# A change to a kernel

A Trainium2 kernel in Tile. Each change is traced through the code before it is run; then its result is given, and at the end why.

## The inputs

From the reference program:

~~~python
D_MODEL = 1024
BATCH = 1
SEQ = 512
DEPTH = 2
HEAD_DIM = 64
EPS = 1e-6
LRU_WIDTH = D_MODEL // 2
LRU_BLOCKS = 8
LRU_BLOCK = LRU_WIDTH // LRU_BLOCKS
LRU_CONV = 4
LRU_C = 8.0
SB_HEADS = 8
SB_WIDTH = SB_HEADS * HEAD_DIM
Q_BLOCK = 128
N_EVEN_SPLITS = 5
SWA_HEADS = D_MODEL // HEAD_DIM
SWA_KV_HEADS = 4
SWA_GROUP = SWA_HEADS // SWA_KV_HEADS
WINDOW = 128
D_FF = 2816
FFN_CONV = 3
N_EVEN = (DEPTH + 1) // 2
N_ODD = DEPTH // 2
kernel_name = "hybrid_rglru_stickbreak_swasink_convffn"
_drawn_inputs = setup_inputs
def setup_inputs(seed: int = 0) -> dict:
    key = jax.random.key(seed)
    ks = iter(jax.random.split(key, 40))
    def nrm(shape, scale):
        return jax.random.normal(next(ks), shape, jnp.float32) * scale
    d = D_MODEL
    u = jax.random.uniform(next(ks), (N_EVEN, LRU_WIDTH), jnp.float32, minval=0.9, maxval=0.999)
    a0 = u ** (1.0 / LRU_C)
    lam = jnp.log(a0) - jnp.log1p(-a0)
    return {
        "x": nrm((BATCH, SEQ, d), 1.0),
        "c": nrm((BATCH, d), 1.0),
        "ada_w": nrm((DEPTH, d, 6 * d), 0.5 * d ** -0.5),
        "ada_b": nrm((DEPTH, 6 * d), 0.02),
        "norm_mix_g": 1.0 + nrm((DEPTH, d), 0.02),
        "norm_ffn_g": 1.0 + nrm((DEPTH, d), 0.02),
        "ev_w_in": nrm((N_EVEN, d, N_EVEN_SPLITS * LRU_WIDTH), d ** -0.5),
        "ev_conv_w": nrm((N_EVEN, LRU_CONV, LRU_WIDTH), LRU_CONV ** -0.5),
        "ev_conv_b": nrm((N_EVEN, LRU_WIDTH), 0.02),
        "ev_wa": nrm((N_EVEN, LRU_BLOCKS, LRU_BLOCK, LRU_BLOCK), LRU_BLOCK ** -0.5),
        "ev_ba": nrm((N_EVEN, LRU_WIDTH), 0.02),
        "ev_wx": nrm((N_EVEN, LRU_BLOCKS, LRU_BLOCK, LRU_BLOCK), LRU_BLOCK ** -0.5),
        "ev_bx": nrm((N_EVEN, LRU_WIDTH), 0.02),
        "ev_lam": lam,
        "ev_qn_g": 1.0 + nrm((N_EVEN, HEAD_DIM), 0.02),
        "ev_kn_g": 1.0 + nrm((N_EVEN, HEAD_DIM), 0.02),
        "ev_w_out": nrm((N_EVEN, LRU_WIDTH + SB_WIDTH, d), (LRU_WIDTH + SB_WIDTH) ** -0.5),
        "od_w_in": nrm((N_ODD, d, (SWA_HEADS + 2 * SWA_KV_HEADS) * HEAD_DIM), d ** -0.5),
        "od_qn_g": 1.0 + nrm((N_ODD, HEAD_DIM), 0.02),
        "od_kn_g": 1.0 + nrm((N_ODD, HEAD_DIM), 0.02),
        "od_sinks": nrm((N_ODD, SWA_HEADS), 1.0),
        "od_w_out": nrm((N_ODD, SWA_HEADS * HEAD_DIM, d), (SWA_HEADS * HEAD_DIM) ** -0.5),
        "ffn_w_gate": nrm((DEPTH, d, D_FF), d ** -0.5),
        "ffn_w_up": nrm((DEPTH, d, D_FF), d ** -0.5),
        "ffn_conv_w": nrm((DEPTH, FFN_CONV, D_FF), FFN_CONV ** -0.5),
        "ffn_conv_b": nrm((DEPTH, D_FF), 0.02),
        "ffn_w_down": nrm((DEPTH, D_FF, d), D_FF ** -0.5),
    }
def setup_inputs(seed=0):
    import zlib
    import numpy as np
    out = dict(_drawn_inputs(seed))
    spreads = {}
    factors = {'norm_mix_g': 8.0,
     'norm_ffn_g': 6.561,
     'ev_conv_b': 3.915,
     'ev_ba': 8.0,
     'ev_bx': 8.0,
     'ev_qn_g': 8.0,
     'ev_kn_g': 8.0,
     'od_qn_g': 8.0,
     'od_kn_g': 8.0,
     'od_sinks': 64.0,
     'ffn_conv_b': 8.0}
    for name, (base, spread) in spreads.items():
        noise = np.random.default_rng([zlib.crc32(name.encode()), seed]).standard_normal(out[name].shape)
        drawn = base * np.exp(spread * noise) if base else spread * noise
        out[name] = __import__('jax').numpy.asarray(drawn.astype(out[name].dtype))
    for name, factor in factors.items():
        out[name] = (out[name] * factor).astype(out[name].dtype)
    return out
~~~

## The kernel

This version passes the check below. Parts that the changes do not touch are left out, as marked.

~~~python
from contextlib import ExitStack
import numpy as np
import concourse.bass as bass
import concourse.tile as tile
from concourse import mybir
from concourse._compat import with_exitstack
F32 = mybir.dt.float32
F32R = mybir.dt.float32r
BF16 = mybir.dt.bfloat16
AF = mybir.ActivationFunctionType
ALU = mybir.AluOpType
P = 128
S = 512
D = 1024
KC = D // P
# ... lines 16 to 24 stand in the diff
_COLS = {}
_n = 0
# ... lines 27 to 34 left out
NCOLS = _n
UNITS = {}
# ... lines 37 to 45 stand in the diff
NUNITS = _u
L0_OUT_STEPS = (5, 6, 8, 9)
L1_Q_STEPS = (1, 3, 5, 7)
L1_OUT_STEPS = (11, 13, 15, 17)
ADA_STEPS = (0, 1, 2, 1, 1)
# ... lines 51 to 57 stand in the diff
    wpool = ctx.enter_context(tc.tile_pool(name="wpool", bufs=4))
    work = ctx.enter_context(tc.tile_pool(name="work", bufs=2))
    pmm = ctx.enter_context(tc.tile_pool(name="pmm", bufs=4, space=bass.MemoryType.PSUM))
    paux = ctx.enter_context(tc.tile_pool(name="paux", bufs=8 - 4, space=bass.MemoryType.PSUM))
    def mm_bank(name):
        return pmm.tile([P, 512], F32, tag="mm", name=name)
    def aux_bank(name):
        return paux.tile([P, 512], F32, tag="aux", name=name)
    def bank(sel, name):
        return aux_bank(name) if sel else mm_bank(name)
    def raw_tile(name):
        return wpool.tile([P, 1024], F32, tag="raw", name=name, bufs=3)
    def pin(i):
        return tc.keep_in_program_order(i)
# ... lines 72 to 77 left out
    hh, hl = h_tiles("h0")
# ... lines 79 to 107 left out
        A.activation(dst, tv, AF.Sqrt, bias=epst)
        V.reciprocal(dst, dst)
    def head_spread(b, d, c):
        e = work.tile([P, NB, P], F32, tag="sq", name=f"e_{c}")
        ev = e.rearrange("p t (i k) -> p t i k", i=2)
        src = d[:, :, c, 0:2].unsqueeze(3).to_broadcast([P, NB, 2, 64])
        A.activation(ev, src, AF.Copy)
        for t in range(NB):
            PE.matmul(b[:, t * P:(t + 1) * P], e[:, t], ident, start=True, stop=True)
    def C(name, i=0, w=1):
# ... lines 118 to 140 stand in the diff
        for i, key in enumerate(keys):
            pending.remove(key)
            spare[key] = prep(key, into=[t[:, i] for t in tiles])
    def prefetch(ahead, pin=lambda i: i):
        while pending and len(ready) < ahead:
            key = pending.pop(0)
            ready[key] = prep(key, None, pin)
    def take(key, ahead=3, pin=lambda i: i):
        if key in spare:
            return spare.pop(key)
        prefetch(1, pin)
        r = ready.pop(key)
# ... lines 153 to 159 stand in the diff
    def copy(on_act, dst, src):
        if on_act:
            A.activation(dst, src, AF.Copy)
        else:
            V.tensor_copy(dst, src)
    def mm3(out, whi, wlo, rhi, rlo, first, last):
        PE.matmul(out, whi, rhi, start=first, stop=False)
        PE.matmul(out, whi, rlo, start=False, stop=False)
        return PE.matmul(out, wlo, rhi, start=False, stop=last)
    ada = const.tile([P, 2, 48], F32, name="ada")
    gs = const.tile([P, 4, KC], F32, name="gs")
    ada_q = [(l, s, m) for l in range(2) for s in (1, 0, 2, 4, 3, 5) for m in range(8)][16:]
    def ada_load(l, s, m):
        t = wpool.tile([P, 1024], F32, tag="adaw", name=f"adaw_{l}_{s}_{m}", bufs=2)
        nc.sync.dma_start(t, adaw[l, s * 8 + m])
        return t
    def ada_col(l, s, m, t):
        return V.tensor_tensor_reduce(
            out=t, in0=t, in1=c_s, scale=1.0, scalar=C(f"ada_b{l}", s * 8 + m),
            op0=ALU.mult, op1=ALU.add, accum_out=ada[:, l, s * 8 + m:s * 8 + m + 1])
    def ada_step(n=1):
        for _ in range(n):
            if ada_q:
                q = ada_q.pop(0)
                t = ada_load(*q)
                with tc.high_priority(offset=-100):
                    pin(ada_col(*q, t))
    def ada_need(l, s):
        while any(q[0] == l and q[1] == s for q in ada_q):
            ada_step()
    def ada_ap(l, s, m, w=1):
        return ada[:, l, s * 8 + m:s * 8 + m + w]
    def make_gs(l, ffn, m=0, w=KC):
# ... lines 193 to 196 left out
    class Norm:
        def __init__(self, l, ffn):
# ... lines 199 to 204 stand in the diff
                return
            s = work.tile([P, S], F32, tag="sq", name=f"sq_{self.tag}_{m}_{sl.start}")
            pin(A.activation(s[:, sl], x[:, m, sl], AF.Square))
            V.tensor_tensor(out=self.acc[:, sl], in0=self.acc[:, sl], in1=s[:, sl], op=ALU.add)
        def rstd(self, sl, parts=None, pin=lambda i: i, b=None):
# ... lines 210 to 219 left out
        def spread(self, pin=lambda i: i):
# ... lines 221 to 224 left out
        def keep(self, b, sl, pin=lambda i: i):
# ... lines 226 to 228 left out
        def chunk(self, m, sl, r=None, pin=lambda i: i, between=lambda: None, then=lambda w: None):
            l, ffn = self.l, self.ffn
            t = work.tile([P, S], F32, tag="ht", name=f"ht_{self.tag}_{m}_{sl.start}")
# ... lines 232 to 234 left out
            sh = ada_ap(l, 3 if ffn else 0, m)
            pin(A.activation(hh[:, m, sl], t[:, sl], AF.Identity, bias=sh))
# ... lines 237 to 242 stand in the diff
                b = self.spread(pin)
                for m in range(KC):
                    self.chunk(m, sl, b)
        def start(self, sl, pin=lambda i: i):
            with tc.high_priority():
                self.rstd(sl, None, pin)
    def preload(func):
        pin(A.activation(dummy, epst, func))
    def proj(bank, w, sl=FULL):
        for k in range(KC):
            ws = slice(k * P, (k + 1) * P)
            mm3(bank[:, sl], w[0][:, ws], w[1][:, ws], hh[:, k, sl], hl[:, k, sl], k == 0, k == KC - 1)
    def add_x(bank, l, s, m, sl):
        V.scalar_tensor_tensor(out=x[:, m, sl], in0=bank[:, sl], scalar=ada_ap(l, s, m), in1=x[:, m, sl],
                               op0=ALU.mult, op1=ALU.add)
# ... lines 258 to 263 stand in the diff
    k2 = [pers.tile([P, 4, S], F32R, name=f"k0_{i}") for i in range(2)]
    kl = [pers.tile([P, 4, S], F32R, name=f"kl0_{i}") for i in range(2)]
# ... lines 266 to 289 left out
    nrm = Norm(0, 0)
# ... lines 291 to 293 left out
        for _ in range(n):
# ... lines 295 to 299 left out
            s = wpool.tile([P, 2, S], F32, tag="whi", name=f"sq0_{m}")
# ... lines 301 to 322 left out
            whi, wlo = (wpool.tile([P, 1024], F32R, tag=n, name=f"{n}_0") for n in ("whi", "wlo"))
            pin(V.tensor_copy(whi, raw))
            return whi, wlo, raw
        whi, wlo, raw = nrm.chunk(0, FULL, rb, pin, first_weights, lambda w:
                                  pin(V.tensor_tensor(out=w[1], in0=w[2], in1=w[0].bitcast(F32), op=ALU.subtract)))
        nrm.keep(rb, FULL, pin)
    def rg_tile(name):
        return pers.tile([P, S], F32, tag="rg", name=name, bufs=8)
    banks = [bank(b >= 4, f"qk{b}") for b in range(8)]
# ... lines 332 to 356 left out
    qlo = keep.tile([P, 4, S], F32R, tag="y0", name="qlo")
    st, done = None, []
    for pair in ((0, 1), (4, 5), (2, 3), (6, 7)):
# ... lines 360 to 362 left out
            s[b] = work.tile([P, S], F32, tag="ht" if b < 4 else "sq", name=f"sqk_{b}", bufs=2)
# ... lines 364 to 374 left out
    for dst, src in ((q2[1][64:128], q2[0][64:128]), (q2[1][0:64], qlo[64:128]), (q2[0][64:128], qlo[0:64])):
        nc.gpsimd.dma_start(dst, src)
    for l in range(2):
        pin(V.scalar_tensor_tensor(out=gg[:, l:l + 1], in0=C(f"qg{l}"), scalar=0.125, in1=C(f"kg{l}"),
                                   op0=ALU.mult, op1=ALU.mult))
    head_columns(rkq, st, 4, "0")
    V.tensor_scalar(out=nrq, in0=rkq, scalar1=-1.0, scalar2=None, op0=ALU.mult)
# ... lines 382 to 384 left out
        kn = work.tile([P, S], F32, tag="ht", name=f"kn_{c}")
        V.scalar_tensor_tensor(out=kn, in0=kraw[c], scalar=gg[:, 0:1], in1=b, op0=ALU.mult, op1=ALU.mult)
        split(k2[0][:, c], kl[0][:, c], kn)
    for k_ in (k2, kl):
        for dst, src in ((k_[1][64:128], k_[0][64:128]), (k_[1][0:64], k_[0][64:128]), (k_[0][64:128], k_[0][0:64])):
# ... lines 390 to 393 left out
    for pair in ((0, 1), (2, 3)):
        r, ig, a, xc, bg, ge = {}, {}, {}, {}, {}, {}
# ... lines 396 to 404 left out
        for c in pair:
            xh, xl = (xcs[:, c % 2, i] for i in range(2))
# ... lines 407 to 414 stand in the diff
                mm3(pb, gwh[:, q * P:(q + 1) * P], gwl[:, q * P:(q + 1) * P], xh, xl, True, True)
# ... lines 416 to 441 left out
    vb = [mm_bank(f"v{t}") for t in range(NB)]
# ... lines 443 to 452 left out
    slots = [wts[0][:, o:o + 1280] for o in (0, 1280, 2560)] + [wts[1][:, 2048 + o:2048 + o + 1280] for o in (0,)]
# ... lines 454 to 507 left out
    def out_m(w, l, m, srch, srcl, sl=FULL, mid=None):
# ... lines 509 to 516 left out
    def out_unit(w, l, u, srch, srcl, sl=FULL, nrm=None):
# ... lines 518 to 521 left out
    def tail(nrm, run, ms, before=lambda: None):
        for m in ms:
            run(m, HALVES[0])
            nrm.square(m, HALVES[0], pin)
        preload(AF.Sqrt)
        before()
        def spread(i):
            pin(i)
            nrm.half(HALVES[0], pin)
        cut = len(ms) // 2
        for m in ms[:cut]:
            last = run(m, HALVES[1])
        pin(last)
        nrm.start(HALVES[0], pin)
        for m in ms[:cut]:
            nrm.square(m, HALVES[1], pin)
        for m in ms[cut:]:
            run(m, HALVES[1], spread if m == ms[-1] else None)
# ... lines 540 to 545 stand in the diff
            out_unit(take(unit(f"l{l}_outB", u)), l, u, srch, srcl, FULL, nrm)
        ws = [take(unit(f"l{l}_outB", u), 1 if u < 3 else 2) for u in (2, 3)]
        tail(nrm, lambda m, sl, mid=None: out_m(ws[m // 2 - 2], l, m, srch, srcl, sl, mid), (4, 5, 6, 7))
        return nrm
    at, ao = 2, 3
# ... lines 551 to 568 left out
    def proj2(pairs, sl):
        for k in range(KC):
# ... lines 571 to 649 stand in the diff
                for s in (1, 2):
                    V.scalar_tensor_tensor(out=t[:, s:], in0=bg[:, :S - s], scalar=C(f"fw{l}", (2 - s) * 22 + f),
                                           in1=t[:, s:], op0=ALU.mult, op1=ALU.add)
                A.activation(t, t, AF.Silu)
                def close():
                    V.scalar_tensor_tensor(out=t, in0=bu, scalar=sign, in1=t, op0=ALU.mult, op1=ALU.mult)
# ... lines 656 to 697 stand in the diff
                        base[0].left += 1
                        base[1].left += 1
                def room(self):
                    n, r = rings[self.tag]
                    return len(r) < n or r[-n].left == 0
# ... lines 703 to 709 stand in the diff
                    if self.t is None and self.base is None:
# ... lines 711 to 726 left out
                def prep(self):
                    if self.w is not None:
                        return
                    self.sum()
                    rings["w"][1].append(Held(self))
                    n = self.width
                    hi, lo = (wpool.tile([P, 1024], F32R, tag=t, name=f"{t}_{self.name}") for t in ("whi", "wlo"))
                    split(hi[:, :n], lo[:, :n], self.t[:, :n])
# ... lines 735 to 761 stand in the diff
                        m = [PE.matmul(out, w[a][:, o:o + P], b[c][:, k], start=slot in "AEF" and k + a + c == 0,
# ... lines 763 to 765 left out
                    if j == 0:
# ... lines 767 to 776 stand in the diff
                        V.tensor_tensor(out=x[:, HI], in0=y[:, LO], in1=s["p5"][:, LO], op=ALU.add)
                    elif slot == "B":
                        V.tensor_tensor(out=y[:, HI], in0=y[:, LO], in1=s["p5"][:, LO], op=ALU.add)
                    elif slot == "C":
                        s["close"] = finish(PAIRS[i] + j, x, y, -1.0)
                    elif slot == "D":
# ... lines 783 to 789 stand in the diff
                    o = slice(k * P, (k + 1) * P)
                    mm3(b, w[0][:, o], w[1][:, o], ah[8 * gi + k], al[8 * gi + k], k == 0, k == 7)
                add_x(b, l, 5, m, FULL)
# ... lines 793 to 798 left out
            def down_rest(w):
                for m in range(4):
                    for k in range(2):
# ... lines 802 to 829 stand in the diff
            order.append((tails[0], lambda w: down_part(1, w), True))
# ... lines 831 to 841 stand in the diff
                        it.load()
                n = 0
# ... lines 844 to 868 stand in the diff
        ada_need(1, 0)
        make_gs(1, 0)
    def kv_start():
        kb = [mm_bank(f"k1_{c}") for c in range(2)]
        vb = [bank(t >= 2, f"v1_{t}") for t in range(NB)]
        kw = [take(unit("l1_k", c), 1, pin) for c in range(2)]
        vw = [take(unit("l1_v", u)) for u in range(2)]
        for sl in HALVES:
# ... lines 877 to 881 left out
            for t in (0, 1) if sl is HALVES[0] else (2, 3):
                ts = slice(t * P, (t + 1) * P)
                for k in range(KC):
                    w, ws = vw[k // 4], slice(k % 4 * 256, (k % 4 + 1) * 256)
                    mm3(vb[t][:, :256], hh[:, k, ts], hl[:, k, ts], w[0][:, ws], w[1][:, ws], k == 0, k == KC - 1)
# ... lines 887 to 895 stand in the diff
    oh, ol = q2
    kh, kl = kept("k1", [P, 4, S])
# ... lines 898 to 902 left out
    s = [work.tile([P, S], F32, tag="sq", name=f"sqk1_{c}", bufs=2) for c in range(2)]
# ... lines 904 to 909 left out
    V.tensor_scalar(out=nsink, in0=C("sinks", 0, 16), scalar1=-1.0, scalar2=None, op0=ALU.mult)
# ... lines 911 to 915 left out
        kn = work.tile([P, S], F32, tag="ht", name=f"kn1_{c}")
        V.scalar_tensor_tensor(out=kn, in0=kraw[:, c], scalar=gg[:, 1:2], in1=b, op0=ALU.mult, op1=ALU.mult)
# ... lines 918 to 938 left out
        ks = slice(256 - nk, 256)
# ... lines 940 to 980 left out
        half, cc = c // 4, c % 4
# ... lines 982 to 985 left out
        s = work.tile([P, S], F32, tag="sq", name=f"sqq1_{c}", bufs=2)
# ... lines 987 to 999 left out
        V.tensor_scalar(out=hs, in0=hs, scalar1=-1.0, scalar2=None, op0=ALU.mult)
# ... lines 1001 to 1005 left out
    for i in range(16 + DO):
# ... lines 1007 to 1014 left out
        if i in L1_OUT_STEPS:
            u = L1_OUT_STEPS.index(i)
            out_unit(take(unit("l1_outA", u)), 1, u, oh[:, 0:4], ol[:, 0:4])
    ada_need(1, 3)
# ... lines 1019 to 1046 stand in the diff
    t = pool.tile([P, 5, 4], F32, name="sp_t")
    m, e, d = (t[:, i] for i in range(3))
    V.tensor_scalar(out=m, in0=lam, scalar1=-1.0, scalar2=0.0, op0=ALU.mult, op1=ALU.max)
    V.tensor_scalar(out=d, in0=lam, scalar1=0.0, scalar2=2.0, op0=ALU.min, op1=ALU.mult)
    V.tensor_tensor(out=d, in0=d, in1=lam, op=ALU.subtract)
# ... lines 1052 to 1054 left out
    V = nc.vector
    m, z, d, z2, s = (t[:, i] for i in range(5))
    V.tensor_scalar(out=d, in0=z, scalar1=2.0, scalar2=None, op0=ALU.add)
    V.reciprocal(d, d)
    V.tensor_tensor(out=z, in0=z, in1=d, op=ALU.mult)
    V.tensor_tensor(out=z2, in0=z, in1=z, op=ALU.mult)
    V.tensor_scalar(out=s, in0=z2, scalar1=1.0 / 17.0, scalar2=None, op0=ALU.mult)
    for k in (15, 13, 11, 9, 7, 5, 3):
        V.scalar_tensor_tensor(out=s, in0=s, scalar=1.0 / k, in1=z2, op0=ALU.add, op1=ALU.mult)
    V.scalar_tensor_tensor(out=s, in0=s, scalar=1.0, in1=z, op0=ALU.add, op1=ALU.mult)
    V.scalar_tensor_tensor(out=s, in0=s, scalar=2.0, in1=m, op0=ALU.mult, op1=ALU.add)
    V.tensor_scalar(out=out[:, 0:4], in0=s, scalar1=8.0, scalar2=None, op0=ALU.mult)
    V.tensor_scalar(out=out[:, 4:8], in0=s, scalar1=-8.0, scalar2=None, op0=ALU.mult)
def _layout(i):
# ... lines 1069 to 1085 left out
    cols = np.concatenate([parts[n] for n in _COLS], axis=1).astype(np.float32)
    xT = np.ascontiguousarray(f["x"][0].T.reshape(KC, P, S).transpose(1, 0, 2))
    adaw = np.ascontiguousarray(f["ada_w"].transpose(0, 2, 1).reshape(2, 48, P, D))
    def mblocks(w):
        k, n = w.shape
        return w.reshape(k // P, P, n // P, P).transpose(2, 1, 0, 3).reshape(n // P, P, k)
# ... lines 1092 to 1099 left out
    gate = np.zeros((4, P, 2, P), np.float32)
# ... lines 1101 to 1104 left out
    u = {
        "l0_qk": kmajor(ev[:, 1024:2048], 1), "l0_v": kmajor(ev[:, 2048:2560], 2),
        "l0_xr": mblocks(ev[:, 0:512]), "l0_gr": mblocks(ev[:, 512:1024]),
# ... lines 1108 to 1144 stand in the diff
    cst[:, 0:128] = np.eye(P)
    cst[0:64, 128 + 32] = 1.0 / 64
    cst[64:128, 128 + 33] = 1.0 / 64
# ... lines 1148 to 1154 stand in the diff
    nc = _bacc.Bacc("TRN2", target_bir_lowering=False, num_devices=1, dynamic_dma_scratch_size=4096)
    arrays, args = {}, []
    for name, a in _layout(inputs).items():
        a = np.ascontiguousarray(a)
        arrays[name] = a
        args.append(nc.dram_tensor(name, a.shape, mybir.dt.from_np(a.dtype), kind="ExternalInput").ap())
    args.append(nc.dram_tensor("outT", (P, KC, S), F32, kind="ExternalOutput").ap())
# ... lines 1162 to 1166 left out
~~~

## The check

Each version is built for the chip and then run in the instruction-level simulator with its race detector on. The run must end, and the outputs must be finite and agree with the reference within bounds. A version can fail by a data race, a semaphore race, a deadlock, NaN or inf, wrong values, a read of memory that it has not written, or a refusal by the build. The simulator fills memory that was never written with NaN and refuses most reads of bytes that still belong to an earlier tile. Tile gives a tile its slot at its first write; tiles of one tag take their slots in the order in which the code first writes them, while other ready work may be reordered; a deadlock over slots is found when the kernel is built.

## Change 1, to the kernel above

~~~diff
--- before.py
+++ after.py
@@ -16,9 +16,9 @@
 NB = S // P
 DFF = 2816
 NFF = DFF // P
-GROUPS = (8, 7, 7)
 PAIRS = tuple(range(2, NFF, 2))
 NST = len(PAIRS)
+NWS = 4 * NST + 3
 DOWN_AFTER = (3, 7)
 EPS = 1e-6
 NEG = -1.0e30
@@ -37,9 +37,9 @@
 _u = 0
 for _name, _w in (
     ("l0_qk", 8), ("l0_v", 4), ("l0_xr", 4), ("l0_gr", 4), ("l0_outA", 4), ("l0_outB", 4),
-    ("g0", 22), ("u0", 22),
+    ("g0", 2), ("u0", 2),
     ("l1_k", 2), ("l1_v", 2), ("l1_q", 8), ("l1_outA", 4), ("l1_outB", 4), ("g1", 2), ("u1", 2),
-    ("d0", 8), ("d1", 16),
+    ("d0", 16), ("d1", 16),
 ):
     UNITS[_name] = _u
     _u += _w
@@ -51,7 +51,7 @@
 FULL = slice(0, S)
 HALVES = (slice(0, S // 2), slice(S // 2, S))
 @with_exitstack
-def trunk(ctx, tc, xT, cvec, cols, adaw, wu, w7, ws, w6, gate, cst, cstb, outT):
+def trunk(ctx, tc, xT, cvec, cols, adaw, wu, ws, w6, gate, cst, cstb, outT):
     nc = tc.nc
     V, A, PE = nc.vector, nc.scalar, nc.tensor
     const = ctx.enter_context(tc.tile_pool(name="const", bufs=1))
@@ -118,23 +118,19 @@
         o, n = _COLS[name]
         assert i + w <= n
         return col[:, o + i:o + i + w]
-    def fetch(key):
-        kind, i = key
-        n = 1024 if kind == "w" else 896
-        raw = raw_tile(f"raw_{kind}{i}")
-        nc.sync.dma_start(raw[:, :n], wu[i] if kind == "w" else w7[i])
+    def fetch(i):
+        raw = raw_tile(f"raw_{i}")
+        nc.sync.dma_start(raw, wu[i])
         return raw
-    def prep(key, raw=None, pin=lambda i: i, into=None):
-        kind, i = key
-        n = 1024 if kind == "w" else 896
-        raw = raw or fetch(key)
+    def prep(i, raw=None, pin=lambda i: i, into=None):
+        raw = raw or fetch(i)
         if into is None:
-            into = [wpool.tile([P, 1024], F32R, tag=t, name=f"{t}_{kind}{i}") for t in ("whi", "wlo")]
+            into = [wpool.tile([P, 1024], F32R, tag=t, name=f"{t}_{i}") for t in ("whi", "wlo")]
         hi, lo = into
-        pin(A.activation(hi[:, :n], raw[:, :n], AF.Copy))
-        pin(V.tensor_tensor(out=lo[:, :n], in0=raw[:, :n], in1=hi[:, :n].bitcast(F32), op=ALU.subtract))
+        pin(A.activation(hi, raw, AF.Copy))
+        pin(V.tensor_tensor(out=lo, in0=raw, in1=hi.bitcast(F32), op=ALU.subtract))
         return hi, lo
-    pending = unit_order()
+    pending = unit_order(0)
     ready = {}
     spare = {}
     def prep_spare(keys, tiles):
@@ -153,7 +149,7 @@
         prefetch(ahead, pin)
         return r
     def unit(name, i=0):
-        return ("w", UNITS[name] + i)
+        return UNITS[name] + i
     def split(dst_hi, dst_lo, src):
         A.activation(dst_hi, src, AF.Copy)
         V.tensor_tensor(out=dst_lo, in0=src, in1=dst_hi.bitcast(F32), op=ALU.subtract)
@@ -199,6 +195,7 @@
             self.l, self.ffn, self.tag = l, ffn, f"{l}_{ffn}"
             self.acc = work.tile([P, S], F32, tag="acc", name=f"acc_{self.tag}", bufs=1)
             self.r = None
+            self.extra = lambda m, sl, t: None
         def square(self, m, sl, pin=lambda i: i):
             if m == 0:
                 A.activation(self.acc[:, sl], x[:, 0, sl], AF.Square)
@@ -237,6 +234,7 @@
             then(w)
             pin(V.scalar_tensor_tensor(out=hl[:, m, sl], in0=t[:, sl], scalar=sh, in1=hh[:, m, sl].bitcast(F32),
                                        op0=ALU.add, op1=ALU.subtract))
+            self.extra(m, sl, t)
             return w
         def half(self, sl, pin=lambda i: i):
             with tc.high_priority():
@@ -258,6 +256,11 @@
     keep = ctx.enter_context(tc.tile_pool(name="keep", bufs=1))
     def kept(name, shape, dtype=F32R):
         return [keep.tile(shape, dtype, tag=f"y{i}", name=f"{name}_{i}") for i in range(2)]
+    fx = ctx.enter_context(tc.tile_pool(name="fx", bufs=1))
+    nsh = const.tile([P, 2, KC], F32, name="nsh")
+    def b_forms(l):
+        V.tensor_scalar(out=nsh[:, l], in0=ada_ap(l, 3, 0, KC), scalar1=-1.0, scalar2=None, op0=ALU.mult)
+        return {n: fx.tile([P, 4, 256], F32, tag=n, name=f"{n}_{l}") for n in ("b11", "n21")}
     lay0 = ExitStack()
     pers = lay0.enter_context(tc.tile_pool(name="l0", bufs=1))
     q2 = [pers.tile([P, 4, S], F32R, name=f"q0_{i}") for i in range(2)]
@@ -407,8 +410,8 @@
             split(xh, xl, xc[c])
             graw = raw_tile(f"graw{c}")
             nc.sync.dma_start(graw[:, :256], gate[c])
-            gwh = pers.tile([P, 256], F32R, tag="gwh", name=f"gwh{c}", bufs=1)
-            gwl = pers.tile([P, 256], F32R, tag="gwl", name=f"gwl{c}", bufs=1)
+            gw = work.tile([P, 2, 256], F32R, tag="sq", name=f"gw{c}")
+            gwh, gwl = gw[:, 0], gw[:, 1]
             split(gwh, gwl, graw[:, :256])
             pr, pi = aux_bank(f"pr{c}"), aux_bank(f"pi{c}")
             for q, pb in ((0, pr), (1, pi)):
@@ -540,6 +543,13 @@
             nrm.square(m, HALVES[1], pin)
     def out_tail(l, srch, srcl, tiles):
         nrm = Norm(l, 1)
+        nrm.forms = b = b_forms(l)
+        def extra(m, sl, t):
+            if m < 4:
+                A.activation(b["b11"][:, m], t[:, sl], AF.Identity, bias=ada_ap(l, 3, m))
+            else:
+                A.activation(b["n21"][:, m - 4], t[:, sl], AF.Identity, bias=nsh[:, l, m:m + 1], scale=-1.0)
+        nrm.extra = extra
         for u in range(2):
             if u == 1:
                 prep_spare([unit(f"{n}{l}", 1) for n in ("g", "u")], tiles)
@@ -571,79 +581,12 @@
             ws = slice(k * P, (k + 1) * P)
             for b, w in pairs:
                 mm3(b[:, sl], w[0][:, ws], w[1][:, ws], hh[:, k, sl], hl[:, k, sl], k == 0, k == KC - 1)
-    def ffn_start(l, nrm, spread_banks=False):
-        banks = []
-        for i in range(2):
-            for n in ("g", "u"):
-                banks.append((bank(spread_banks and n == "u", f"{n}{l}_{i}"), take(unit(f"{n}{l}", i), 2 - len(banks), pin)))
-        for sl in HALVES:
-            if sl is HALVES[1]:
-                nrm.start(sl)
-                nrm.half(sl)
-                prefetch(2)
-            for i in (((0, 1, 2, 3),), ((0, 1), (2, 3)))[sl.start > 0]:
-                proj2([banks[j] for j in i], sl)
-        return [b[0] for b in banks]
-    def ffn(l, early, nxt=None, before=None, after=None):
-        with tc.tile_pool(name=f"ffn{l}", bufs=2) as pool:
-            f = 0
-            for gi, gn in enumerate(GROUPS):
-                acts = []
-                for _ in range(gn):
-                    if f < 2:
-                        bg, bu = early[2 * f:2 * f + 2]
-                    else:
-                        bg, bu = mm_bank(f"g{l}_{f}"), mm_bank(f"u{l}_{f}")
-                        proj(bg, take(unit(f"g{l}", f)))
-                        proj(bu, take(unit(f"u{l}", f)))
-                    t = pool.tile([P, S], F32, tag="gt", name=f"gt{l}_{f}")
-                    A.activation(t, bg, AF.Identity, bias=C(f"fb{l}", f), scale=C(f"fw{l}", 44 + f))
-                    for s in (1, 2):
-                        V.scalar_tensor_tensor(out=t[:, s:], in0=bg[:, :S - s], scalar=C(f"fw{l}", (2 - s) * 22 + f),
-                                               in1=t[:, s:], op0=ALU.mult, op1=ALU.add)
-                    A.activation(t, t, AF.Silu)
-                    V.tensor_tensor(out=t, in0=t, in1=bu, op=ALU.mult)
-                    ah = pool.tile([P, S], F32R, tag="ah", name=f"ah{l}_{f}", bufs=12)
-                    al = pool.tile([P, S], F32R, tag="al", name=f"al{l}_{f}", bufs=12)
-                    split(ah, al, t)
-                    acts.append((ah, al))
-                    f += 1
-                    ada_step(3)
-                ada_need(l, 5)
-                last = gi == len(GROUPS) - 1
-                def down(w, m, sl, mid=None):
-                    b = aux_bank(f"d{l}_{gi}_{m}_{sl.start}")
-                    for k in range(gn):
-                        ws = slice(k * P, (k + 1) * P)
-                        i = mm3(b[:, sl], w[0][:, ws], w[1][:, ws], acts[k][0][:, sl], acts[k][1][:, sl], k == 0, k == gn - 1)
-                        if mid and k == 1:
-                            mid(i)
-                    add_x(b, l, 5, m, sl)
-                    if last and nxt is None:
-                        nc.sync.dma_start(outT[:, m, sl], x[:, m, sl])
-                    return i
-                def key(m):
-                    return unit(f"d{l}", m) if gi == 0 else ("w7", (gi - 1) * 8 + m)
-                if not last or nxt is None:
-                    for m in range(KC):
-                        w = take(key(m))
-                        for sl in HALVES if last and m == KC - 1 else (FULL,):
-                            down(w, m, sl)
-                    continue
-                for m in range(KC - 2):
-                    if m == 4:
-                        prep_spare([unit("l1_v", u) for u in range(2)], kept("spare1", [P, 2, 1024]))
-                    down(take(key(m)), m, FULL)
-                    nxt.square(m, FULL)
-                ws = [take(key(m), 1 if m < KC - 1 else 2) for m in (KC - 2, KC - 1)]
-                tail(nxt, lambda m, sl, mid=None: down(ws[m - KC + 2], m, sl, mid), (KC - 2, KC - 1), before)
-                return after()
-    def ffn_pairs(l, early):
+    def ffn(l, nrm, nxt=None, before=None, after=None):
         LO, HI = HALVES
         with tc.tile_pool(name=f"ffn{l}", bufs=2) as pool:
             G, ah, al = nc.gpsimd, {}, {}
-            def act_tiles(name):
-                return [pool.tile([P, S], F32R, tag=t, name=f"{t}{name}", bufs=10) for t in ("ah", "al")]
+            def act_tiles(name, shape=(P, S), dtype=F32R):
+                return [pool.tile(list(shape), dtype, tag=t, name=f"{t}{name}", bufs=8) for t in ("ah", "al")]
             def finish(f, bg, bu, sign):
                 t = pool.tile([P, S], F32, tag="gt", name=f"gt{l}_{f}")
                 A.activation(t, bg, AF.Identity, bias=C(f"fb{l}", f), scale=C(f"fw{l}", 44 + f))
@@ -656,42 +599,25 @@
                     ah[f], al[f] = act_tiles(f"{l}_{f}")
                     split(ah[f], al[f], t)
                 return close
-            def pair_of(t):
-                return [t[:, i] for i in range(2)]
-            n1 = pair_of(pool.tile([P, 2, 4, 256], F32R, tag="n1", name="n1", bufs=1))
-            n2, t3 = (pair_of(t) for t in kept("forms", [P, 2, 4, 256]))
-            half = [slice(0, 4), slice(4, 8)]
-            b11, b21 = ([h[:, k, LO] for h in (hh, hl)] for k in half)
-            b22 = [h[:, half[1], HI] for h in (hh, hl)]
-            t4 = [h[:, half[0], HI] for h in (hh, hl)]
-            def whole(name, k, sl):
-                r = []
-                for i in range(2):
-                    t = pool.tile([P, 2, 256], F32, tag=("ah", "al")[i], name=f"{name}_{i}", bufs=10)
-                    ks = slice(4 * k + 2 * i, 4 * k + 2 * i + 2)
-                    G.tensor_tensor(out=t, in0=hh[:, ks, sl].bitcast(F32), in1=hl[:, ks, sl].bitcast(F32), op=ALU.add)
-                    r.append(t)
-                return r
-            def form(dst, out, a, b, neg):
-                for i in range(2):
-                    if neg:
-                        V.scalar_tensor_tensor(out=out[i], in0=a[i], scalar=-1.0, in1=b[i], op0=ALU.mult, op1=ALU.subtract)
-                    else:
-                        V.tensor_tensor(out=out[i], in0=a[i], in1=b[i], op=ALU.subtract)
-                    ks = slice(2 * i, 2 * i + 2)
-                    split(dst[0][:, ks], dst[1][:, ks], out[i])
-            r11, r12 = whole("r11", 0, LO), whole("r12", 0, HI)
-            form(n1, r11, r11, r12, False)
-            r22, r21 = whole("r22", 1, HI), whole("r21", 1, LO)
-            form(n2, r11, r11, r22, True)
-            form(t3, r12, r22, r12, False)
-            form(t4, r11, r11, r21, True)
-            for f in range(2):
-                finish(f, early[2 * f], early[2 * f + 1], 1.0)()
-            rings = {"raw": (3, []), "sw": (4, []), "adaw": (2, []), "w": (4, [])}
+            early = [bank(n == "u", f"{n}{l}_{i}") for i in range(2) for n in ("g", "u")]
+            units = [unit(f"{n}{l}", i) for i in range(2) for n in ("g", "u")]
+            pairs = [(b, take(u, 2 - j, pin)) for j, (b, u) in enumerate(zip(early, units))]
+            proj2(pairs, LO)
+            b11, n21 = (nrm.forms[n] for n in ("b11", "n21"))
+            n12, b22 = act_tiles(f"n12_{l}", (P, 2, 256), F32), act_tiles(f"b22_{l}", (P, 2, 256), F32)
+            def extra(m, sl, t):
+                if m < 4:
+                    A.activation(n12[m // 2][:, m % 2], t[:, sl], AF.Identity, bias=nsh[:, l, m:m + 1], scale=-1.0)
+                else:
+                    A.activation(b22[m // 2 - 2][:, m % 2], t[:, sl], AF.Identity, bias=ada_ap(l, 3, m))
+            nrm.extra = extra
+            nrm.start(HI)
+            nrm.half(HI)
+            rings = {"raw": (3, []), "sw": (6, []), "adaw": (2, []), "w": (4, [])}
             class Item:
-                def __init__(self, name, src, tag, width=1024, plus=None, base=None):
+                def __init__(self, name, src, tag, width=1024, plus=None, base=None, ada=None):
                     self.name, self.src, self.tag, self.width, self.plus, self.base = name, src, tag, width, plus, base
+                    self.ada = ada
                     self.left = 1
                     self.t = self.sums = self.w = None
                     if base is not None:
@@ -703,7 +629,7 @@
                 def tile(self):
                     assert self.room(), self.name
                     rings[self.tag][1].append(self)
-                    bufs = {"raw": 3, "sw": 4, "adaw": 2}[self.tag]
+                    bufs = rings[self.tag][0]
                     p = pool if self.tag == "sw" else wpool
                     self.t = p.tile([P, 1024], F32, tag=self.tag, name=f"r_{self.name}", bufs=bufs)
                 def load(self):
@@ -735,27 +661,58 @@
                     self.w = hi, lo
                     self.left -= 1
             class Held:
-                def __init__(self, item):
-                    item.held, self.left = self, 1
+                def __init__(self, item=None):
+                    self.left = 1
+                    if item is not None:
+                        item.held = self
             blocks = []
             for i in range(NST):
-                b = [ws[4 * i + j] for j in range(4)]
-                a11, a12 = Item(f"a11_{i}", b[0], "raw"), Item(f"a12_{i}", b[1], "raw")
-                a22 = Item(f"a22_{i}", b[3], "sw")
-                s1, s3 = Item(f"s1_{i}", b[2], "sw", plus=b[3]), Item(f"s3_{i}", b[2], "sw", plus=b[0])
-                s2 = Item(f"s2_{i}", None, "adaw", base=(s1, a11))
-                s4 = Item(f"s4_{i}", None, "adaw", base=(s2, a12))
+                b = [ws[l * NWS + 4 * i + j] for j in range(4)]
+                a11, a12 = Item(f"a11_{l}_{i}", b[0], "raw"), Item(f"a12_{l}_{i}", b[1], "raw")
+                a22 = Item(f"a22_{l}_{i}", b[3], "sw")
+                s1, s3 = Item(f"s1_{l}_{i}", b[2], "sw", plus=b[3]), Item(f"s3_{l}_{i}", b[2], "sw", plus=b[0])
+                s2 = Item(f"s2_{l}_{i}", None, "adaw", base=(s1, a11))
+                s4 = Item(f"s4_{l}_{i}", None, "adaw", base=(s2, a12))
                 blocks.append({"A": a11, "B": s3, "C": s4, "D": a22, "E": a12, "F": s1, "G": s2})
-            forms = {"A": b11, "B": t3, "C": b22, "D": t4, "E": b21, "F": n1, "G": n2}
+            def pair_of(t):
+                return [t[:, i] for i in range(2)]
+            n1 = pair_of(pool.tile([P, 2, 4, 256], F32R, tag="n1", name=f"n1_{l}", bufs=1))
+            ks = [slice(0, 4), slice(4, 8)]
+            p11, p21, p22, t4 = ([h[:, ks[k], sl] for h in (hh, hl)] for k, sl in ((0, LO), (1, LO), (1, HI), (0, HI)))
+            def add_to(a, b):
+                for i in range(2):
+                    G.dma_start(a[i], b[i], accum_op=ALU.add)
+            def split_form(dst, src, neg=False):
+                for i in range(2):
+                    hi, lo = (d[:, 2 * i:2 * i + 2] for d in dst)
+                    A.activation(hi, src[i], AF.Copy, scale=-1.0 if neg else 1.0)
+                    if neg:
+                        V.scalar_tensor_tensor(out=lo, in0=src[i], scalar=-1.0, in1=hi.bitcast(F32), op0=ALU.mult, op1=ALU.subtract)
+                    else:
+                        V.tensor_tensor(out=lo, in0=src[i], in1=hi.bitcast(F32), op=ALU.subtract)
+            def twos(t):
+                return [t[:, 2 * i:2 * i + 2] for i in range(2)]
+            fb, fn = twos(b11), twos(n21)
+            def first_form():
+                add_to(fb, n12)
+                split_form(n1, fb)
+            def other_forms():
+                b, n = fb, fn
+                add_to(b, b22)
+                split_form(n2, b, True)
+                add_to(b22, n12)
+                add_to(b, n)
+                split_form(t3, b22)
+                split_form(t4, b)
             st = [{} for _ in range(NST)]
             def product(i, slot):
                 w, b = blocks[i][slot].w, forms[slot]
                 for j in range(2):
                     s = st[i].setdefault(j, {})
                     if slot == "A":
-                        s["y"] = aux_bank(f"y{i}_{j}")
+                        s["y"] = aux_bank(f"y{l}_{i}_{j}")
                     if slot == "E":
-                        s["x"] = mm_bank(f"x{i}_{j}")
+                        s["x"] = mm_bank(f"x{l}_{i}_{j}")
                     out = s["x"][:, HI] if slot in "CF" else s["x"][:, LO] if slot == "E" else s["y"][:, LO]
                     for k in range(4):
                         o = j * 512 + k * P
@@ -767,10 +724,10 @@
                         head = first
                     x, y = s.get("x"), s["y"]
                     if slot == "A":
-                        s["p1"] = work.tile([P, S], F32, tag="sq", name=f"p1_{i}_{j}")
+                        s["p1"] = work.tile([P, S], F32, tag="sq", name=f"p1_{l}_{i}_{j}")
                         A.activation(s["p1"][:, LO], y[:, LO], AF.Copy)
                     elif slot == "F":
-                        s["p5"] = work.tile([P, S], F32, tag="ht", name=f"p5_{i}_{j}")
+                        s["p5"] = work.tile([P, S], F32, tag="ht", name=f"p5_{l}_{i}_{j}")
                         A.activation(s["p5"][:, LO], x[:, HI], AF.Copy)
                         V.tensor_tensor(out=x[:, LO], in0=x[:, LO], in1=s["p1"][:, LO], op=ALU.add)
                     elif slot == "G":
@@ -783,7 +740,10 @@
                         s["close"]()
             def out_x(b, m, sl):
                 add_x(b, l, 5, m, sl)
-                nc.sync.dma_start(outT[:, m, sl], x[:, m, sl])
+                if nxt is None:
+                    nc.sync.dma_start(outT[:, m, sl], x[:, m, sl])
+                elif sl is FULL:
+                    nxt.square(m, sl)
             def down(gi, m, w):
                 b = mm_bank(f"d{l}_{gi}_{m}")
                 for k in range(8):
@@ -802,28 +762,39 @@
                         o = slice(m * 256 + k * P, m * 256 + (k + 1) * P)
                         mm3(part[m], w[0][:, o], w[1][:, o], ah[20 + k], al[20 + k], False, k == 1)
                     out_x(part[m], m, FULL)
-            def down_last(m, w):
-                b = bank(m % 2, f"d{l}_2_{m}")
-                for sl in HALVES if m == KC - 1 else (FULL,):
+            def down_last(m, w, sls, mid=None):
+                for sl in sls:
+                    b = bank(m % 2, f"d{l}_2_{m}_{sl.start}")
                     for k in range(6):
                         o = slice(k * P, (k + 1) * P)
-                        mm3(b[:, sl], w[0][:, o], w[1][:, o], ah[16 + k][:, sl], al[16 + k][:, sl], k == 0, k == 5)
+                        i = mm3(b[:, sl], w[0][:, o], w[1][:, o], ah[16 + k][:, sl], al[16 + k][:, sl], k == 0, k == 5)
+                        if mid and k == 1:
+                            mid(i)
                     out_x(b, m, sl)
+                return i
             order = []
             def slot(i, n):
                 order.append((blocks[i][n], lambda w: product(i, n), True))
-            tails = [Item(f"dt{i}", ws[4 * NST + i], "raw") for i in range(3)]
+            def ada_item():
+                if ada_q:
+                    q = ada_q.pop(0)
+                    order.append((Item("ada_%d_%d_%d" % q, adaw[q[0], q[1] * 8 + q[2]], "sw", ada=q), None, True))
+            tails = [Item(f"dt{l}_{i}", ws[l * NWS + 4 * NST + i], "raw") for i in range(3)]
             for i in range(NST):
                 slot(i, "A")
                 if i:
                     for n in "BCD":
                         slot(i - 1, n)
+                if l == 0 and i > 1:
+                    ada_item()
                 for n in "EFG":
                     slot(i, n)
                 if i in DOWN_AFTER:
                     gi = DOWN_AFTER.index(i)
                     for m in range(KC):
-                        order.append((Item(f"d{gi}_{m}", wu[UNITS["d1"] + 8 * gi + m], "raw"),
+                        ada_item()
+                        ada_item()
+                        order.append((Item(f"d{l}_{gi}_{m}", wu[UNITS[f"d{l}"] + 8 * gi + m], "raw"),
                                       lambda w, gi=gi, m=m: down(gi, m, w), True))
             order.append((tails[0], lambda w: down_part(0, w), False))
             slot(NST - 1, "B")
@@ -831,11 +802,15 @@
             slot(NST - 1, "C")
             slot(NST - 1, "D")
             order.append((tails[1], lambda w: (down_part(2, w), down_part(3, w)), True))
+            ada_item()
+            ada_item()
             order.append((tails[2], down_rest, True))
-            for m in range(4, KC):
-                order.append((Item(f"d2_{m}", w6[m - 4], "raw", 768), lambda w, m=m: down_last(m, w), True))
-            def upkeep(c):
-                for it, _, _ in order[c:c + 9]:
+            last = [Item(f"d{l}_2_{m}", w6[l * 4 + m - 4], "raw", 768) for m in range(4, KC)]
+            for m in range(4, KC if nxt is None else KC - 2):
+                sls = HALVES if m == KC - 1 else (FULL,)
+                order.append((last[m - 4], lambda w, m=m, sls=sls: down_last(m, w, sls), True))
+            def upkeep(c, sums=4):
+                for it, _, _ in order[c:c + 12]:
                     if it.t is None and it.base is None:
                         if not it.room():
                             break
@@ -844,25 +819,56 @@
                 for it, _, _ in order[c:]:
                     if it.plus is not None or it.base is not None:
                         n += 1
-                        if n > 4:
+                        if n > sums:
                             break
                         if not it.sums:
                             if it.base is None and it.t is None or it.base and not (
                                     it.room() and all(b.t is not None for b in it.base)):
                                 continue
                             it.sum()
-                for it, _, _ in order[c:c + 4]:
-                    r = rings["w"][1]
-                    if it.w is None:
-                        if len(r) >= 4 and r[-4].left or it.t is None and not it.room():
+                n = 0
+                for it, _, _ in order[c:]:
+                    if it.ada is None:
+                        n += 1
+                        if n > 4:
                             break
-                        it.prep()
-            for c, (it, run, last) in enumerate(order):
+                        r = rings["w"][1]
+                        if it.w is None:
+                            if len(r) >= 4 and r[-4].left or it.t is None and not it.room():
+                                break
+                            it.prep()
+            rings["w"][1].extend(Held() for _ in range(2))
+            upkeep(0, 2)
+            first_form()
+            for i in ((0, 1), (2, 3)):
+                proj2([pairs[j] for j in i], HI)
+            n2, t3 = (pair_of(t) for t in kept(f"forms{l}", [P, 2, 4, 256]))
+            forms = {"A": p11, "B": t3, "C": p22, "D": t4, "E": p21, "F": n1, "G": n2}
+            other_forms()
+            for held in rings["w"][1][:2]:
+                held.left = 0
+            for f in range(2):
+                finish(f, early[2 * f], early[2 * f + 1], 1.0)()
+            for c, (it, run, done) in enumerate(order):
                 upkeep(c)
+                if it.ada is not None:
+                    with tc.high_priority(offset=-100):
+                        pin(ada_col(*it.ada, it.t))
+                    it.left = 0
+                    continue
                 it.prep()
                 run(it.w)
-                if last:
+                if done:
                     it.held.left = 0
+            if nxt is None:
+                return None
+            pending.extend(unit_order(1))
+            prep_spare([unit("l1_v", u) for u in range(2)], kept("spare1", [P, 2, 1024]))
+            for it in last[2:]:
+                it.prep()
+            prefetch(1)
+            tail(nxt, lambda m, sl, mid=None: down_last(m, last[m - 4].w, (sl,), mid), (KC - 2, KC - 1), before)
+            return after()
     nrm1 = Norm(1, 0)
     def before_l1():
         ada_need(1, 1)
@@ -887,9 +893,8 @@
         return kb, vb
     hh, hl = h_tiles("h1")
     nrm = out_tail(0, *q2, kept("spare0", [P, 2, 1024]))
-    early = ffn_start(0, nrm)
     lay0.close()
-    kb, vb = ffn(0, early, nrm1, before_l1, kv_start)
+    kb, vb = ffn(0, nrm, nrm1, before_l1, kv_start)
     lay1 = ExitStack()
     pl = lay1.enter_context(tc.tile_pool(name="l1", bufs=1))
     q2 = [pl.tile([P, KC, S], F32R, name=f"q1_{i}") for i in range(2)]
@@ -1019,28 +1024,22 @@
     ada_need(1, 4)
     make_gs(1, 1)
     nrm = out_tail(1, oh[:, 4:8], ol[:, 4:8], kept("spare2", [P, 2, 1024]))
-    early = ffn_start(1, nrm, True)
     lay1.close()
-    ffn_pairs(1, early)
-def unit_order():
+    ffn(1, nrm)
+def unit_order(l):
     def w(name, idx):
-        return [("w", UNITS[name] + i) for i in idx]
-    def ffn(l):
-        o, f = [], 0
-        for gi, gn in enumerate(GROUPS):
-            for _ in range(gn):
-                o += w(f"g{l}", (f,)) + w(f"u{l}", (f,))
-                f += 1
-            o += w("d0", range(8)) if gi == 0 else [("w7", (gi - 1) * 8 + m) for m in range(8)]
-        return o
-    order = w("l0_qk", range(8))
-    for pair in ((0, 1), (2, 3)):
-        order += w("l0_xr", pair) + w("l0_gr", pair)
-    order += w("l0_v", range(4)) + w("l0_outA", range(4)) + w("l0_outB", range(4)) + ffn(0)
-    order += w("l1_k", range(2)) + w("l1_v", range(2)) + w("l1_q", range(8))
-    order += w("l1_outA", range(4)) + w("l1_outB", range(4))
+        return [UNITS[name] + i for i in idx]
+    order = []
+    if l == 0:
+        order += w("l0_qk", range(8))
+        for pair in ((0, 1), (2, 3)):
+            order += w("l0_xr", pair) + w("l0_gr", pair)
+        order += w("l0_v", range(4)) + w("l0_outA", range(4)) + w("l0_outB", range(4))
+    else:
+        order += w("l1_k", range(2)) + w("l1_v", range(2)) + w("l1_q", range(8))
+        order += w("l1_outA", range(4)) + w("l1_outB", range(4))
     for i in range(2):
-        order += w("g1", (i,)) + w("u1", (i,))
+        order += w(f"g{l}", (i,)) + w(f"u{l}", (i,))
     return order
 def softplus_exp(nc, pool, lam):
     V, A = nc.vector, nc.scalar
@@ -1108,37 +1107,26 @@
         "l0_outA": pairs(f["ev_w_out"][0][0:512]), "l0_outB": pairs(f["ev_w_out"][0][512:1024]),
         "l1_k": mblocks(od[:, 1024:1280]), "l1_v": kmajor(od[:, 1280:1536], 4), "l1_q": mblocks(od[:, 0:1024]),
     }
-    w7, ws, w6 = [], [], []
+    ws, w6 = [], []
     rows = f["od_w_out"][0].reshape(2, 2, 4, 64, D).transpose(0, 2, 1, 3, 4).reshape(D, D)
     u["l1_outA"], u["l1_outB"] = pairs(rows[0:512]), pairs(rows[512:1024])
     for l in range(2):
         g, up = mblocks(f["ffn_w_gate"][l]), mblocks(f["ffn_w_up"][l])
         wd = f["ffn_w_down"][l]
-        if l == 1:
-            u["g1"], u["u1"] = g[:2], up[:2]
-            for i in PAIRS:
-                for m in (g, up):
-                    b = m[i:i + 2].reshape(2, P, 2, 512).transpose(2, 1, 0, 3).reshape(2, P, 1024)
-                    ws += [b[0:1], b[1:2]]
-            u["d1"] = np.concatenate([mblocks(wd[:8 * P]), mblocks(wd[8 * P:16 * P])])
-            b = mblocks(wd[16 * P:])
-            for m in (0, 2):
-                ws.append(np.concatenate([b[m, :, :512], b[m + 1, :, :512]], axis=1)[None])
-            ws.append(np.concatenate([b[m, :, 512:] for m in range(4)], axis=1)[None])
-            w6 = b[4:]
-            continue
-        u["g0"], u["u0"] = g, up
-        o = 0
-        for gi, gn in enumerate(GROUPS):
-            b = mblocks(wd[o * P:(o + gn) * P])
-            o += gn
-            if gi == 0:
-                u[f"d{l}"] = b
-            else:
-                w7.append(b)
+        u[f"g{l}"], u[f"u{l}"] = g[:2], up[:2]
+        for i in PAIRS:
+            for m in (g, up):
+                b = m[i:i + 2].reshape(2, P, 2, 512).transpose(2, 1, 0, 3).reshape(2, P, 1024)
+                ws += [b[0:1], b[1:2]]
+        u[f"d{l}"] = np.concatenate([mblocks(wd[:8 * P]), mblocks(wd[8 * P:16 * P])])
+        b = mblocks(wd[16 * P:])
+        for m in (0, 2):
+            ws.append(np.concatenate([b[m, :, :512], b[m + 1, :, :512]], axis=1)[None])
+        ws.append(np.concatenate([b[m, :, 512:] for m in range(4)], axis=1)[None])
+        w6.append(b[4:])
     wu = np.concatenate([u[n] for n in UNITS], axis=0)
     assert wu.shape == (NUNITS, P, 1024)
-    w7, ws = np.concatenate(w7, axis=0), np.concatenate(ws, axis=0)
+    ws, w6 = np.concatenate(ws, axis=0), np.concatenate(w6, axis=0)
     import ml_dtypes
     i_ = np.arange(P)
     cst = np.zeros((P, 450), np.float32)
@@ -1148,7 +1136,7 @@
     cst[:, 194:322] = np.where(i_[None, :] > i_[:, None], 0.0, NEG)
     cst[:, 322:450] = np.where(i_[None, :] <= i_[:, None], 0.0, NEG)
     cstb = np.concatenate([np.eye(P), np.where(i_[None, :] < i_[:, None], 0.0, NEG)], axis=1).astype(ml_dtypes.bfloat16)
-    return {"xT": xT, "cvec": f["c"].reshape(1, D), "cols": cols, "adaw": adaw, "wu": wu, "w7": w7, "ws": ws, "w6": w6, "gate": gate.reshape(4, P, 256), "cst": cst, "cstb": cstb}
+    return {"xT": xT, "cvec": f["c"].reshape(1, D), "cols": cols, "adaw": adaw, "wu": wu, "ws": ws, "w6": w6, "gate": gate.reshape(4, P, 256), "cst": cst, "cstb": cstb}
 def kernel(**inputs):
     import concourse.bacc as _bacc
     from concourse.bass_utils import run_bass_kernel_spmd as _run
~~~

### Trace

1. Hunks in order.
- Constants: `GROUPS` goes, `NWS = 4 * NST + 3` comes; units `g0`, `u0` fall to 2 and `d0` rises to 16.
- `trunk` loses `w7`; `fetch`/`prep`/`unit` use integer keys; `pending = unit_order(0)`.
- `Norm` gains the hook `extra`, called at the end of `chunk`.
- Pool `fx` (tags `b11`, `n21`, [P,4,256] F32, bufs 1), const tile `nsh`, `b_forms`.
- Gate weights move from `gwh`/`gwl` to one `gw` of work tag `sq`.
- `out_tail` installs an `extra` for the low half.
- `ffn_start`, the old `ffn` and `ffn_pairs` merge into one `ffn`: `ah`/`al` bufs 8, `sw` bufs 6, forms built by accumulating DMAs, two `Held()` stand-ins, ada items in `order`, `down_last` per half, a tail for layer 0.
- `unit_order(l)` and the host layout: `ws`, `w6` for both layers.

2. Host arrays. NST = 10, so each layer appends 40 blocks [1,P,1024] and 3 tail blocks: 43 = NWS. `ws[l * NWS + 4 * NST + i]` reaches 43+40+2 = 85 of 86. `w6` joins two [4,P,768] arrays and `w6[l * 4 + m - 4]` reaches 7. `d0` and `d1` have 8+8 blocks and are read at `8 * gi + m` up to 15. The returned dict and the `trunk` signature both run adaw, wu, ws, w6, gate. These close.

3. Unit queue. `unit_order(0)` ends g0_0, u0_0, g0_1, u0_1. At u = 1 of `out_tail`, `prep_spare` removes the units with index 1. After u = 0 with ahead 3, `ready` holds outB 1 to 3, so both keys are still pending. `ffn` takes with ahead 2, 1, 0, -1: g0_0, u0_0, then two from `spare`. Pending is then empty and `prefetch` is harmless. `pending.extend(unit_order(1))` comes before `prep_spare` removes the two `l1_v`, so `remove` finds them.

4. Forms, values. The low-half hook gives b11 = r11 (m<4) and n21 = -r21 through `bias=nsh, scale=-1.0`. The high-half hook gives n12 = -r12, b22 = r22.
`first_form`: b11 becomes r11-r12; the old n1 was r11-r12.
`other_forms`: b becomes r11-r12+r22, and n2 is its negative; old: -(r11-r12)-r22. b22 becomes r22-r12 = old t3. b then adds -r21; old t4: -(n2)-r21 = r11-r12+r22-r21. All four agree. In the negated split, hi = -src and lo = -src-hi.

5. Forms, shapes and order. `twos(b11)` gives [P,2,256] pieces, matching `n12[i]`. `n12[m // 2][:, m % 2]` covers m 0..3 and `b22[m // 2 - 2]` covers m 4..7. `tail` calls `nrm.half` only for `HALVES[0]`, and `nrm.extra = extra` is replaced before `nrm.half(HI)`, so neither hook gets the wrong half. t4 overwrites `hh[:, 0:4, HI]`; `other_forms()` comes after both `proj2(..., HI)` calls.
Could an accumulate meet another access of its bytes? The Trainium skill's DMA page warns that a write landing between the accumulate's read and write is lost, so the earlier DMA must be waited for. Here every access is to a named pool tile: `add_to(b, b22)` after `add_to(fb, n12)` is a write after a write, and `add_to(b22, n12)` is a write after a read. Tile tracks both and places the semaphores. Source and destination are F32 in SBUF on the GpSimd queue, where accumulation belongs. This closes.

6. `ah`/`al` slots. n12 and b22 take two of 8, then f 0..5 take six, f 6 waits for n12 and f 7 for b22, both last read in the forms. Down group 0 follows block 3's E, F, G and needs ah 0..7; block 2's D (f 6, 7) precedes it. Block 3's D (f 8, 9) comes after all eight downs, so the eight slots are free. Group 1 at i = 7 needs 8..15; block 6's D gives 14, 15. The last group holds 16..21. Eight suffice.

7. `whi`/`wlo`, 4 slots. g_0 and u_0 are live until `proj2` HI. The ring starts [H, H]; `upkeep(0, 2)` prepares A0 and E0, then `r[-4].left` is 1 and it breaks. Their slots belonged to outB 2 and 3, whose matmuls were emitted in the tail. After HI the two stand-ins are cleared and F0, G0 may follow. No cycle.

8. `sw`, 6 slots. Order in a middle trip: A_i, B, C, D of i-1, ada, E_i, F_i, G_i. At item c all earlier sw items are spent: s3 and a22 on prep, ada by `it.left = 0`, s1 once s2 is summed, which is no later than G_i, before the next sw item's turn. So `r[-6].left` is 0 and an ada item always has its `t`. In the down run, a12_3 stays in the raw ring until s4_3 is summed; `upkeep` reaches s4_3 within four sums, and its adaw slot needs s4_2 spent, which C_2 did. d2 can load.

9. Ada values. The queue order per layer is 1, 0, 2, 4, 3, 5. Once (0,3) is done the head is at or after (0,5,0). Items at i = 2, 3 and two before each down give 4 columns before down 0, 6 before down 1, 8 before down 2. `add_x` of column m is always covered. Layer 0 pops up to 42, and `ada_need(1, 1)`, `ada_need(1, 0)` finish any rest. In layer 1 two are popped before each down, which covers (1,5) too.
`b_forms(0)` reads `ada_ap(0, 3)` at the start of `out_tail(0)`. For layer 1 `ada_need(1, 3)` is printed before it; the layer 0 counterpart is left out, so that stays open.

10. Squares and work tags. `out_x` squares m 0..3 in `down_rest` and m 4, 5 in `down_last`; `tail` itself squares m 6, 7. m = 0 comes first and writes `acc`. p1 tiles (`sq`) are last read at F_9, before these squares; the `ht` tiles p5 use another tag.

11. Tail. `last[2:]` are outside `order` for layer 0, so only `it.prep()` can load them. `prep` calls `self.sum()`, whose body is left out. `upkeep` tests `it.t is None and not it.room()` before `prep`, which is consistent with `prep` loading by itself. The raw ring has room: dt2 and d2_4 are spent. d2_6, d2_7, l1_k0, l1_k1 fill four weight slots; the next unit takes d2_6's after its matmuls.
y0/y1 pass spare0, forms0, spare1, k1, each after the previous one's last reader.

12. PSUM. Early g is in `mm`, early u in `aux`, two each, leaving two `aux` for the norm's spread. d_6 halves use `mm`, d_7 halves `aux`; `mid` puts the spread in another bank, so the open group keeps its bits.

13. Gate tile. `gw` is 2 KiB, equal to other `sq` tiles; the split writes it before `mm3`. `sq` users among the left-out lines of that pair loop cannot be checked.

14. Space. The layer 1 ffn pool was 40+16+8+4 = 68 KiB and is now 32+24+8+4 = 68; `fx` adds 8 KiB throughout, and the l0 pool gives 2 back. The total cannot be formed from the printed pools.

15. Weighing. No fault follows from the printed lines. The riskiest new accesses are the in-place accumulates on `b11` and `b22`, closed by Tile's dependencies. What remains is the extra 8 KiB, the `sum` body, the layer 0 ada timing and the `sq` users among the left-out lines. The forecast is a pass.

Verdict before the run: it passes the check (chance of passing: 76 in 100).

### Result

The version passed the check. It also gave the right result on a Trainium2 chip.

## Why change 1 passed

A near version deadlocked:

~~~text
DeadlockException: Deadlock detected!
Tile forms0_0_2322 (needed by I-2366, InstActivation from kernel.py::688) is waiting for a slot of tag 'y0' of pool 'keep' (bufs=1); all of that tag's slots are held by spare0_0_1882.
Tile r_s1_0_2_2703 (needed by I-2704, InstDMACopy from kernel.py::638) is waiting for a slot of tag 'sw' of pool 'ffn0' (bufs=6); all of that tag's slots are held by r_a22_0_0_2334, r_a22_0_1_2600, r_ada_0_5_3_2633, r_s1_0_1_2500, r_s3_0_0_2332, r_s3_0_1_2534.
Tile r_s4_0_1_2744 (needed by I-2745, InstTensorTensor from kernel.py::650) is waiting for a slot of tag 'adaw' of pool 'wpool' (bufs=2); all of that tag's slots are held by r_s2_0_1_2635, r_s4_0_0_2340.
[cut]
~~~

From that version to this one (the hunks that bear on the fault; 3 others are left out):

~~~diff
--- before.py
+++ after.py
@@ -676,8 +678,6 @@
                 return [t[:, i] for i in range(2)]
             n1 = pair_of(pool.tile([P, 2, 4, 256], F32R, tag="n1", name=f"n1_{l}", bufs=1))
-            n2, t3 = (pair_of(t) for t in kept(f"forms{l}", [P, 2, 4, 256]))
             ks = [slice(0, 4), slice(4, 8)]
             p11, p21, p22, t4 = ([h[:, ks[k], sl] for h in (hh, hl)] for k, sl in ((0, LO), (1, LO), (1, HI), (0, HI)))
-            forms = {"A": p11, "B": t3, "C": p22, "D": t4, "E": p21, "F": n1, "G": n2}
             def add_to(a, b):
                 for i in range(2):
@@ -693,8 +693,10 @@
             def twos(t):
                 return [t[:, 2 * i:2 * i + 2] for i in range(2)]
-            def make_forms():
-                b, n = twos(b11), twos(n21)
-                add_to(b, n12)
-                split_form(n1, b)
+            fb, fn = twos(b11), twos(n21)
+            def first_form():
+                add_to(fb, n12)
+                split_form(n1, fb)
+            def other_forms():
+                b, n = fb, fn
                 add_to(b, b22)
                 split_form(n2, b, True)
@@ -836,8 +838,14 @@
                                 break
                             it.prep()
-            upkeep(0)
-            make_forms()
+            rings["w"][1].extend(Held() for _ in range(2))
+            upkeep(0, 2)
+            first_form()
             for i in ((0, 1), (2, 3)):
                 proj2([pairs[j] for j in i], HI)
+            n2, t3 = (pair_of(t) for t in kept(f"forms{l}", [P, 2, 4, 256]))
+            forms = {"A": p11, "B": t3, "C": p22, "D": t4, "E": p21, "F": n1, "G": n2}
+            other_forms()
+            for held in rings["w"][1][:2]:
+                held.left = 0
             for f in range(2):
                 finish(f, early[2 * f], early[2 * f + 1], 1.0)()
~~~

The weak point is the first write of `forms0` in tag `y0` of `keep`, with bufs=1. The slot's previous tile, `spare0_0`, holds split weights for the second early gate and up blocks. `proj2([pairs[j] for j in i], HI)` is their last reader.

The near version ran all of `make_forms()` before that loop. Its `split_form(n2, b, True)` needs the `y0` slot, which waits for `proj2` on HI. Those matmuls stood after the forms, whose `t4` overwrites `hh[:, ks[0], HI]`, an operand of theirs. The `t4` split follows the n2 split through the in-place sums on `b`, so the ring closes. The message names its head: `forms0_0` waits for `y0`, "held by spare0_0". The `sw` and `adaw` waits are likely downstream.

Of the split forms, the passing version writes only `n1`, a pool tile, before HI. It puts `kept(f"forms{l}"...)` and `other_forms()` after the loop, so the last read of `spare0` and of the old `hh` half stands before the writes that replace them. The stand-ins count the two `whi`/`wlo` slots of the early weights. Whether the version needs them was not run. The rule comes from the message and Tile's slots: with one buffer, the slot frees after its holder's last use, which must not depend on the tile that waits.

The trace in hindsight. The forecast was right. Step 5 decided it, by placing `other_forms()` after both HI projections because `t4` overwrites `hh`. Step 11 gave the slot half in one clause, "y0/y1 pass spare0, forms0, spare1, k1, each after the previous one's last reader", without quoting the reader or joining the two halves into a ring. Step 7 counted the stand-ins correctly. The pass settles the open doubts on left-out lines: the body of `sum` (step 11), the timing of layer 0's ada columns (step 9), other `sq` users (step 13) and the space total (step 14).

To carry over. When a one-buffer tag passes from preloaded weights to derived operands, find the last reader of the old tile, and check that it comes before the new tile's first write and does not depend on anything computed after that write.
